# A change to a kernel

A Trainium2 kernel in raw Bass. Each change is traced through the code before it is run; then its result is given, and at the end why.

## The inputs

From the reference program:

~~~python
D_MODEL = 1024
BATCH = 1
SEQ = 1024
DEPTH = 1
DEC_BATCH = 1
DEC_SEQ = 1024
PAST_LEN = 128
GRID_W = 64
MIX_WIDTH = D_MODEL
MLSTM_WIDTH = MIX_WIDTH // 2
MLSTM_HEADS = 4
MLSTM_HEAD_DIM = MLSTM_WIDTH // MLSTM_HEADS
MLSTM_CHUNK = 128
NA_WIDTH = MIX_WIDTH - MLSTM_WIDTH
NA_HEAD_DIM = 64
NA_HEADS = NA_WIDTH // NA_HEAD_DIM
NA_MAX_KH = 8
NA_KW = 16
N_GATE_COLS = 2 * 2 * MLSTM_HEADS
IN_SPLITS = (MLSTM_WIDTH, MLSTM_WIDTH, MLSTM_WIDTH, MLSTM_WIDTH, N_GATE_COLS, NA_WIDTH, NA_WIDTH, NA_WIDTH)
IN_COLS = sum(IN_SPLITS)
IN_SPLIT_POINTS = tuple(int(s) for s in np.cumsum(IN_SPLITS)[:-1])
N_EXPERTS = 16
EC_CAPACITY_FACTOR = 2
D_EXPERT = D_MODEL
N_MOD = 6
RMS_EPS = 1e-6
kernel_name = "hymba_mlstm_natten_ec_encoder"
_drawn_inputs = setup_inputs
def setup_inputs(seed: int = 0) -> dict:
    key = jax.random.key(seed)
    ks = jax.random.split(key, 24)
    nrm = lambda k, shape, s: jax.random.normal(k, shape, jnp.float32) * s
    gain = lambda k, shape: 1.0 + 0.05 * jax.random.normal(k, shape, jnp.float32)
    b_i = nrm(ks[10], (DEPTH, 2, MLSTM_HEADS), 0.1)
    b_f = jnp.linspace(3.0, 6.0, MLSTM_HEADS) + nrm(ks[11], (DEPTH, 2, MLSTM_HEADS), 0.1)
    return {
        'x_prompt': nrm(ks[0], (BATCH, SEQ, D_MODEL), 1.0),
        'x_sample': nrm(ks[1], (DEC_BATCH, DEC_SEQ, D_MODEL), 1.0),
        'c_prompt': nrm(ks[2], (BATCH, D_MODEL), 1.0),
        'c_sample': nrm(ks[3], (DEC_BATCH, D_MODEL), 1.0),
        'w_ada': nrm(ks[4], (DEPTH, D_MODEL, N_MOD * D_MODEL), 0.5 * D_MODEL ** -0.5),
        'b_ada': nrm(ks[5], (DEPTH, N_MOD * D_MODEL), 0.01),
        'g_pre_mix': gain(ks[6], (DEPTH, D_MODEL)),
        'g_post_mix': gain(ks[7], (DEPTH, D_MODEL)),
        'w_in': nrm(ks[8], (DEPTH, D_MODEL, IN_COLS), D_MODEL ** -0.5),
        'b_gates': jnp.stack([b_i, b_f], axis=2),
        'g_mlstm': gain(ks[12], (DEPTH, MLSTM_HEADS, MLSTM_HEAD_DIM)),
        'na_rel_bias': nrm(ks[13], (DEPTH, NA_HEADS, 2 * NA_MAX_KH - 1, 2 * NA_KW - 1), 0.1),
        'w_out': nrm(ks[14], (DEPTH, MIX_WIDTH, D_MODEL), MIX_WIDTH ** -0.5),
        'g_pre_ffn': gain(ks[15], (DEPTH, D_MODEL)),
        'g_post_ffn': gain(ks[16], (DEPTH, D_MODEL)),
        'w_router': nrm(ks[17], (DEPTH, D_MODEL, N_EXPERTS), D_MODEL ** -0.5),
        'w_expert_gate': nrm(ks[18], (DEPTH, N_EXPERTS, D_MODEL, D_EXPERT), D_MODEL ** -0.5),
        'w_expert_up': nrm(ks[19], (DEPTH, N_EXPERTS, D_MODEL, D_EXPERT), D_MODEL ** -0.5),
        'w_expert_down': nrm(ks[20], (DEPTH, N_EXPERTS, D_EXPERT, D_MODEL), D_EXPERT ** -0.5),
    }
def setup_inputs(seed=0):
    import zlib
    import numpy as np
    out = dict(_drawn_inputs(seed))
    spreads = {}
    factors = {'g_post_ffn': 4.048}
    for name, (base, spread) in spreads.items():
        noise = np.random.default_rng([zlib.crc32(name.encode()), seed]).standard_normal(out[name].shape)
        drawn = base * np.exp(spread * noise) if base else spread * noise
        out[name] = __import__('jax').numpy.asarray(drawn.astype(out[name].dtype))
    for name, factor in factors.items():
        out[name] = (out[name] * factor).astype(out[name].dtype)
    return out
~~~

## The kernel

This version passes the check below. Parts that the changes do not touch are left out, as marked.

~~~python
import numpy as np
import concourse.bass as bass
from concourse import mybir
from contextlib import ExitStack
F32 = mybir.dt.float32
F32R = mybir.dt.float32r
U32 = mybir.dt.uint32
ALU = mybir.AluOpType
ACT = mybir.ActivationFunctionType
AX = mybir.AxisListType
P = 128
GROUPS = 2
SEQ = 1024
D = 1024
KC = D // P
TT = SEQ // P
HALF = 512
# ... lines 18 to 23 left out
A_HEADS = 8
A_DIM = 64
GRID_W = 64
N_EXPERTS = 16
# ... lines 28 to 30 left out
ONE = 1
# ... lines 32 to 48 left out
    def part(self, shape, dt=F32):
        n = 1
        for size in shape[1:]:
            n *= size
        cols = self.pool[0:shape[0], self.taken:self.taken + n]
        self.taken += n
        names = "abcd"[:len(shape) - 1]
        cols = cols.rearrange(f"p ({' '.join(names)}) -> p {' '.join(names)}", **dict(zip(names, shape[1:])))
        return cols if dt == F32 else cols.bitcast(dt)
# ... lines 58 to 61 left out
    def soft_sem(self, name):
        self.soft.append(self.nc.alloc_semaphore(f"{self.stage}_{name}"))
        return self.soft[-1]
# ... lines 65 to 76 left out
        self.stream, self.done = stream, 0
# ... lines 78 to 84 left out
UNITS = {"m": ((0, "f"), (1, "f"), (4, "t"), (5, "t")), "n": ((2, "f"), (3, "f"), (6, "t"))}
VOV = {4: 0, 5: 1, 6: 2}
# ... lines 87 to 91 left out
        for part, units in UNITS.items():
# ... lines 93 to 104 left out
    first = [min(b for b, at in enumerate(blocks) if at[1] == h) for h in range(len(halves))]
    return halves, blocks, first, last
HALVES, BLOCKS, FIRST, LAST = proj_plan()
# ... lines 108 to 136 left out
CH = GRID_W // QC
# ... lines 138 to 151 left out
BWD = 32
R = BWD + M_HEADS
# ... lines 154 to 161 left out
def front(nc, io):
    with ExitStack() as ctx:
# ... lines 164 to 168 left out
        def at(name, offset, shape, dt=F32):
# ... lines 170 to 184 left out
        ps = ctx.enter_context(nc.psum_tensor("banks", [P, BANKS, HALF], F32))
        h_hi = at("h_hi", 0, [P, KC, SEQ], F32R)
        h_raw = at("h_raw", 32768, [P, KC, SEQ])
        h_lo = at("h_lo", 32768, [P, KC, SEQ], F32R)
# ... lines 189 to 198 left out
        scale = c.take("scale", [P, GROUPS, KC])
        mhalf = c.take("mhalf", [P, KC])
        ss = c.take("ss", [P, 4, 2])
        mean = c.take("mean", [P, 4])
# ... lines 203 to 266 left out
        qs = c.take("qs", [P, 2, SEQ])
# ... lines 268 to 270 left out
        rows = [c.take("rows0", [P, 3, D])]
# ... lines 272 to 293 left out
        h2 = c.take("h2", [P, 2, D])
# ... lines 295 to 309 left out
        turned, hf_ready, h_ready = sem("turned"), sem("hf_ready"), sem("h_ready")
# ... lines 311 to 321 left out
        rows_stored, cols_turned, cols_ready = sem("rows_stored"), sem("cols_turned"), sem("cols_ready")
# ... lines 323 to 338 left out
        h_turned, hT_ready, l_done, l_ready, e_ready, aff_ready, a_turned, aT_ready = (
            sem(n) for n in ("h_turned", "hT_ready", "l_done", "l_ready", "e_ready", "aff_ready", "a_turned", "aT_ready"))
# ... lines 341 to 359 left out
        ox_view, x1_view, h2_view = tok("x"), tok("x1"), tok("h2")
# ... lines 361 to 380 left out
        def _(sp):
# ... lines 382 to 392 left out
            def store(b):
# ... lines 394 to 405 left out
                else:
                    for i in range(2):
                        n = g * 4 + 2 * half
                        dst = io["vov"][VOV[u], n:n + 2, (2 * a + i) * P:(2 * a + i + 1) * P, :].rearrange("h p n -> p h n")
                        sp.dma_start(dst, stage[:, b % 2, i * QW:(i + 1) * QW].rearrange("p (h n) -> p h n", n=P)).then_inc(stored[b % 2], 16)
            def rows_step(g, k):
# ... lines 412 to 428 left out
                elif k == 10:
                    sp.wait_ge(row_cross, g + 1)
                    for d, at_, _ in HEAD_ROWS:
                        for i, rows_ in enumerate((ms, gm)):
                            dst = io["ends"][g, 2 + i, d * BWD:(d + 1) * BWD, :].rearrange("(h c) a -> h (c a)", c=C)
# ... lines 434 to 871 left out
        def _(act):
# ... lines 873 to 899 left out
            def make_h(q, k):
                g, half = q // 2, q % 2
                cut = slice(half * HALF, (half + 1) * HALF)
# ... lines 903 to 906 left out
                nc.scalar.activation(h_raw[:, k, cut], ps[:, PH, :] if q else h_raw[:, k, cut], ACT.Identity,
                                     scale=scale[:, g, k:k + 1], bias=mods[:, 0, k, g:g + 1]).then_inc(hf_ready, 1)
# ... lines 909 to 928 left out
            def split_o(i):
                c, a = i // 4, i % 4
                act.wait_ge(o_loaded[i], 16)
                cut = (slice(None), slice(2 * a, 2 * a + 2), slice(c * HALF, (c + 1) * HALF))
# ... lines 933 to 948 left out
            def out_squares(src, n):
                for i in range(2):
                    act.drain()
                    nc.scalar.activation(junk[:, :], src[:, i * HALF:(i + 1) * HALF], ACT.Square,
                                         accum_out=o_ss[:, 2 * n + i:2 * n + i + 1]).then_inc(osq_ready, 1)
# ... lines 954 to 1041 left out
            def attention(g):
# ... lines 1043 to 1057 left out
                for n in range(SLOTS + 1):
                    if n >= 2:
                        give(n - 2)
                    if n < SLOTS:
                        w = WIN[n % RB]
                        for hh in range(2):
                            i, at_ = 2 * n + hh, n % 2 * 2 + hh
                            act.wait_ge(sc_ready, 2 * u0 + i + 1)
                            nc.scalar.activation(sc[:, at_, 0:w], sc[:, at_, 0:w], ACT.Exp, scale=-1.0, bias=nmax[:, i % 8:i % 8 + 1],
                                                 accum_out=sums[:, i % 8:i % 8 + 1]).then_inc(exp_ready, 1)
# ... lines 1068 to 1159 left out
        def _(dve):
# ... lines 1161 to 1173 left out
            def split_h(q, k):
                half = q % 2
                dve.wait_ge(hf_ready, KC * q + k + 1)
                cut = slice(half * HALF, (half + 1) * HALF)
# ... lines 1178 to 1236 left out
            def split_o(i):
                c, a = i // 4, i % 4
                dve.wait_ge(o_hi_ready, i + 1)
                cut = (slice(None), slice(2 * a, 2 * a + 2), slice(c * HALF, (c + 1) * HALF))
# ... lines 1241 to 1253 left out
            def make_rows(g):
                dve.wait_ge(rows_loaded[g], 80)
                nc.vector.tensor_tensor(rows[g][:, 0, :], rows[g][:, 0, :], gains[g][:, 0, :], ALU.mult)
                nc.vector.scalar_tensor_tensor(rows[g][:, 1, :], rows[g][:, 1, :], 1.0, gains[g][:, 1, :], ALU.add, ALU.mult).then_inc(rows_made, 1)
                dve.drain()
# ... lines 1259 to 1365 left out
            def attention(g):
# ... lines 1367 to 1374 left out
                for n in range(SLOTS + 1):
                    if n < SLOTS:
# ... lines 1377 to 1382 left out
                        for hh in range(2):
# ... lines 1384 to 1387 left out
                            nc.vector.tensor_tensor_reduce(out=sc[:, at_, 0:w], in0=ps[:, PS + hh, 0:w],
                                                           in1=bias[gr % 2][:, hh, WIN_AT[rb]:WIN_AT[rb] + w], scale=-1.0, scalar=3e38,
                                                           op0=ALU.add, op1=ALU.min, accum_out=nmax[:, i % 8:i % 8 + 1]).then_inc(sc_ready, 1)
                    fill.tick(1)
                    if n < SLOTS:
                        for hh in range(2):
# ... lines 1394 to 1397 left out
                            nc.vector.tensor_scalar(sc[:, at_, 0:w], sc[:, at_, 0:w], rsum[:, i % 8:i % 8 + 1], None, ALU.mult).then_inc(pr_ready, 1)
# ... lines 1399 to 1401 left out
            def mlstm(g):
# ... lines 1403 to 1424 left out
                def finish_head(n, piece):
# ... lines 1426 to 1443 left out
                    elif piece == 2:
                        dve.wait_ge(hb_ready, n + 1)
                        nc.vector.tensor_tensor(h, h, nd[j][:, C:2 * C, 0:M_DIM], ALU.add).then_inc(mhf_ready, 1)
# ... lines 1447 to 1450 left out
                    elif piece == 4:
# ... lines 1452 to 1455 left out
                        nc.vector.tensor_scalar(mss[:, :], mss[:, :], 1.0 / M_DIM, EPS, ALU.mult, ALU.add).then_inc(mmean_ready, 1)
                    else:
                        dve.wait_ge(mr_ready, n + 1)
                        nc.vector.tensor_tensor(og[:, :, :], og[:, :, :], wide(mr[:, :]), ALU.mult).then_inc(hn_ready, 1)
# ... lines 1460 to 1496 left out
        def _(pe):
# ... lines 1498 to 1500 left out
            def turn_x(q, k):
# ... lines 1502 to 1509 left out
                mm.then_inc(turned, 1)
# ... lines 1511 to 1528 left out
            def products(b, u):
                section, hu, a, t = BLOCKS[b]
                g, _, kind = form(b)
                slot = hu % 2
                for k in (2 * u, 2 * u + 1):
                    if b >= 2 and section[0] == "m" and b - SECTION[section][0] in (0, 4):
                        pe.wait_ge(h_ready, KC * (2 * g + t) + k + 1)
                    if kind == "g":
                        for i, part in enumerate(h):
                            for j in range(4):
                                mm = nc.tensor.matmul(ps[32 * j:32 * j + GATES, b % 2, 0:QW], wg[:, k, :], part[:, k, j * QW:(j + 1) * QW].bitcast(F32),
                                                      start=(k == 0 and i == 0), stop=(k == KC - 1 and i == 1))
                    else:
                        for i, (x1, x2) in enumerate(PASSES):
                            start, stop = k == 0 and i == 0, k == KC - 1 and i == 2
                            mm = nc.tensor.matmul(ps[:, b % 2, :], w[x1][:, slot, k, a * P:(a + 1) * P], h[x2][:, k, t * HALF:(t + 1) * HALF], start=start, stop=stop)
                return mm
# ... lines 1546 to 1554 left out
            def stream():
                for k in range(KC):
                    if k % 4 == 0:
                        pe.wait_ge(w_lo_ready, k // 4 + 1)
                    pe.wait_ge(h_ready, k + 1)
# ... lines 1560 to 1602 left out
            def out_y(t, u):
# ... lines 1604 to 1608 left out
                for k in (u % 4 * 2, u % 4 * 2 + 1):
                    if t == 0:
                        pe.wait_ge(o_lo_ready, 4 * half + k // 2 + 1)
                    for i, (m, ww) in enumerate(((mx_hi, o_hi), (mx_hi, o_lo), (mx_lo, o_hi))):
# ... lines 1613 to 1616 left out
            def turn_h2(t, half):
# ... lines 1618 to 1620 left out
                else:
                    need(pe, l_ready, t)
                    need(pe, aT_ready, t - 1)
                    pe.wait_ge(cols_ready, 4)
                for i in range(4):
                    k = half * 4 + i
                    mm = nc.tensor.transpose(ps[:, PX, i * P:(i + 1) * P], h2[:, t % 2, k * P:(k + 1) * P], ident[:, :])
                mm.then_inc(h_turned, 1)
# ... lines 1629 to 1667 left out
            def attention(g):
                u0 = g * SLOTS
                def scores(n):
# ... lines 1671 to 1674 left out
                    for i, (q, k) in enumerate(((q_hi, k_hi), (q_hi, k_lo), (q_lo, k_hi))):
# ... lines 1676 to 1680 left out
                def turn(n):
                    rb = n % RB
                    pe.wait_ge(pr_ready, 2 * (u0 + n) + 2)
                    need(pe, pt_ready, 2 * (u0 + n))
                    for hh in range(2):
                        for k in range(NCH[rb]):
                            k0 = WIN[rb] - CHUNK if k == NCH[rb] - 1 else k * CHUNK
                            mm = nc.tensor.transpose(ps[0:CHUNK, PT + hh, k * P:(k + 1) * P], sc[:, n % 2 * 2 + hh, k0:k0 + CHUNK], ident[:, :])
                    mm.then_inc(p_turned, 1)
# ... lines 1690 to 1703 left out
                for n in range(SLOTS + 1):
# ... lines 1705 to 1707 left out
                    if n >= 1:
                        turn(n - 1)
# ... lines 1710 to 1712 left out
            def mlstm(g):
# ... lines 1714 to 1750 left out
                def step(n, i):
# ... lines 1752 to 1760 left out
                    for d, k in ((0, i), (1, C - 1 - i)):
                        mm = nc.tensor.matmul(ps[:, PAB[i % 2], d * V1:(d + 1) * V1], E[j][:, d, k * P:(k + 1) * P], v1[j][:, k, :], start=True, stop=(i == 0))
                        if i:
                            mm = nc.tensor.matmul(ps[:, PAB[i % 2], d * V1:(d + 1) * V1], qs[:, d, k * P:(k + 1) * P], cst[:, i % 2, d, :], start=False, stop=True)
# ... lines 1765 to 1779 left out
                for n in range(n0, n1):
                    for i in range(C):
                        if i + 2 < C:
                            state(n, i + 1)
                        step(n, i)
# ... lines 1785 to 1813 left out
def experts(nc, io):
    NE = N_EXPERTS
    R = GROUPS * NE
    ROUNDS = CAP // 8
    PIECE = 2
    NP = KC // PIECE
    GATE, UP, DOWN = range(3)
    ZEROS = GROUPS * TT
# ... lines 1822 to 1829 stand in the diff
    mats = [io[f"w_expert_{n}"].rearrange("e (q a p) n -> e q p a n", p=P, a=PIECE) for n in ("gate", "up", "down")]
    with ExitStack() as ctx:
        s = Space(nc, ctx, "moe", words=21 * P)
        ident = s.part([P, P])
        aff = s.part([R, SEQ])
        left = s.part([R, SEQ])
        gate = s.part([R, CAP])
        index = s.part([R, CAP], U32)
        index_f = s.part([R, CAP])
        row0 = s.part([R, 1])
        gate_c = s.part([P, R])
        index_c = s.part([P, R], U32)
        zero = s.sb("zero", [P, D])
# ... lines 1843 to 1849 stand in the diff
        wf = s.sb("wf", [P, NP, PIECE, D])
        w_hi = s.sb("w_hi", [P, NP, PIECE, D], F32R)
        w_lo = s.sb("w_lo", [P, NP, PIECE, D], F32R)
        xe = s.sb("xe", [P, GROUPS, D])
        x_hi = s.sb("x_hi", [P, 2, GROUPS, KC, P], F32R)
        x_lo = s.sb("x_lo", [P, 2, GROUPS, KC, P], F32R)
        hid = s.sb("hid", [P, GROUPS, D])
        h_hi = s.sb("h_hi", [P, GROUPS, KC, P], F32R)
        h_lo = s.sb("h_lo", [P, GROUPS, KC, P], F32R)
        ye = s.sb("ye", [P, GROUPS, D])
        rows = s.sb("rows", [P, GROUPS, D])
        fy = s.sb("fy", [P, 2, D])
        fx = s.sb("fx", [P, 2, D])
        acc = s.ps("acc", [P, 2, BK, HALF])
# ... lines 1864 to 1867 left out
        cols_ready = s.sem("cols_ready")
        w_loaded = s.sems("w_loaded", NP)
        w_hi_ready = s.sem("w_hi_ready")
        w_lo_ready = s.sem("w_lo_ready")
        piece_done = s.sem("piece_done")
        gcol_ready = s.sem("gcol_ready")
        gathered = s.soft_sem("gathered")
        x_turned = s.sem("x_turned")
        x_hi_ready = s.sem("x_hi_ready")
        x_ready = s.sem("x_ready")
        silu_ready = s.sem("silu_ready")
        hid_ready = s.sem("hid_ready")
        h_turned = s.sem("h_turned")
        h_hi_ready = s.sem("h_hi_ready")
        h_ready = s.sem("h_ready")
        ye_ready = s.sem("ye_ready")
        added = s.soft_sem("added")
# ... lines 1885 to 1891 stand in the diff
            if step == GATE:
                at = 0 if isinstance(e, int) and e == 0 else 3 * e - 1
            elif step == UP:
                at = 3 * e + 1
            else:
                at = 3 * e + (2 if isinstance(e, int) and e == NE - 1 else 3)
            return at * NP + q
        def over_experts(eng, body):
            with eng.Fori(0, FIRST // 2) as i:
                for j in range(2):
                    body(i * 2 + j, j)
# ... lines 1903 to 1909 stand in the diff
        def _(sp):
            sp.dma_start(aff[:, :], io["aff"].rearrange("g e t -> (g e) t")).then_inc(a_loaded, 16)
            def load(e, step, first=False):
                for q in range(NP):
                    if not first:
                        sp.wait_ge(w_lo_ready, ONE + piece(e, step, q) - NP + 1)
                    sp.dma_start(wf[:, q, :, :], mats[step][e, q]).then_inc(w_loaded[q], 16)
            load(0, GATE, True)
            def body(e, j):
                load(e, UP)
                if isinstance(e, int) and e == FIRST:
                    for g in range(GROUPS):
                        sp.dma_start(rows[:, g, :], mod_row[g, GATE2:GATE2 + 1, :].to_broadcast([P, D])).then_inc(rows_loaded, 16)
                    sp.dma_start(fy[:, 0, :], io["g_post_ffn"].to_broadcast([P, D])).then_inc(rows_loaded, 16)
                if not is_last(e):
                    load(e + 1, GATE)
                load(e, DOWN)
            over_experts(sp, body)
        @block.gpsimd
        def _(pool):
            nc.gpsimd.memset(zero[:, :], 0.0)
            nc.gpsimd.memset(row0[:, :], float(SEQ))
            nc.gpsimd.memset(mhalf[:, :], -0.5)
            identity(nc, pool, ident)
            pool.drain()
            nc.gpsimd.affine_select(out=row0[:, :], in_=row0[:, :], compare_op=ALU.is_ge, fill=0.0, base=-NE,
                                    pattern=[[0, 1]], channel_multiplier=1).then_inc(ready, 1)
            for t in range(ZEROS):
                pool.dma_start(io["y"][t * P:(t + 1) * P, :], zero[:, :]).then_inc(added, 16)
            pool.wait_ge(cols_ready, ONE + 2)
            by_expert = lambda t, e: t[:, :].rearrange("p (g e) -> p g e", g=GROUPS)[:, :, bass.ds(e, 1)].squeeze(2)
# ... lines 1941 to 1958 stand in the diff
            def load_unit(n):
                j = n % 2
                g, t, e = units[n]
                if n >= 2:
                    pool.wait_ge(out_stored[j], 16 * (n // 2))
                if t is not None:
# ... lines 1965 to 1975 stand in the diff
            def store_unit(n):
                j = n % 2
# ... lines 1978 to 1987 stand in the diff
                ns = window(e)
                if ns:
                    if ns[0] == 0:
                        pool.wait_ge(rows_made, 1)
                    pool.wait_ge(added, (ZEROS + e * GROUPS) * 16)
# ... lines 1993 to 1998 stand in the diff
                            store_unit(n)
# ... lines 2000 to 2011 stand in the diff
        @block.scalar
        def _(act):
            def split(e, step, qs=range(NP), first=False):
                for q in qs:
                    n = piece(e, step, q)
                    act.wait_ge(w_loaded[q], ONE + piece(e, step, 0) * (16 // NP) + 16)
# ... lines 2018 to 2025 stand in the diff
            def silu(e, j, first=False):
                act.wait_ge(piece_done, ONE + piece(e, GATE, NP))
                if not first:
                    act.wait_ge(h_turned, ONE + e * BK)
                for b in range(BK):
# ... lines 2031 to 2041 stand in the diff
                j = n % 2
                if n < LAST:
                    act.wait_ge(fy_loaded[j], 16 * (n // 2 + 1))
# ... lines 2045 to 2051 stand in the diff
            silu(0, 0, True)
# ... lines 2053 to 2079 stand in the diff
        @block.vector
        def _(dve):
            dve.wait_ge(a_loaded, ONE + 16)
            src = aff
            for r in range(ROUNDS):
                c = slice(8 * r, 8 * r + 8)
                nc.vector.max(gate[:, c], src[:, :])
                dve.drain()
# ... lines 2088 to 2092 left out
            dve.wait_ge(ready, ONE + 1)
            nc.vector.tensor_copy(index_f[:, :], index[:, :])
            dve.drain()
            nc.vector.tensor_scalar(index_f[:, :], index_f[:, :], row0[:, :], None, ALU.add).then_inc(top_ready, 1)
            dve.wait_ge(top_turned, ONE + 1)
            nc.vector.tensor_copy(gate_c[:, :], acc[:, 0, 0, 0:R]).then_inc(cols_ready, 1)
            nc.vector.tensor_copy(index_c[:, :], acc[:, 0, 0, R:2 * R]).then_inc(cols_ready, 1)
            def split(e, step, qs=range(NP)):
# ... lines 2101 to 2114 stand in the diff
                dve.wait_ge(y_sq, n + 1)
                nc.vector.tensor_scalar(y_ss[:, n % 2:n % 2 + 1], y_ss[:, n % 2:n % 2 + 1], 1.0 / D, EPS, ALU.mult, ALU.add).then_inc(y_mean, 1)
# ... lines 2117 to 2137 stand in the diff
            split(0, UP)
# ... lines 2139 to 2184 stand in the diff
            pe.wait_ge(top_ready, ONE + 1)
# ... lines 2186 to 2204 stand in the diff
                    mm.then_inc(done, 1)
            def turn_x(e, j, first=False):
                pe.wait_ge(gathered, (e + 1) * GROUPS * 16)
# ... lines 2208 to 2234 stand in the diff
                        ("gates_t", [GROUPS, GATES, SEQ]), ("nmx", [GROUPS, 2, M_HEADS, SEQ]), ("sint", [GROUPS, 2, M_HEADS, SEQ]),
                        ("sold", [GROUPS, 2, M_HEADS, SEQ // P]), ("ends", [GROUPS, 4, 64, 1]),
                        ("mix_t", [GROUPS, KC, P, SEQ]), ("x1", [GROUPS * SEQ, D]), ("h2", [GROUPS * SEQ, D]),
                        ("aff", [GROUPS, N_EXPERTS, SEQ]), ("y", [GROUPS * SEQ, D])):
        io[name] = nc.dram_tensor(f"scratch_{name}", shape, F32, kind="Internal").ap()
    front(nc, io)
    experts(nc, io)
def na_windows(rel_bias):
    flat = np.concatenate([rel_bias.reshape(-1), np.full(1, NEG, rel_bias.dtype)])
    rows, kh, kw = SEQ // GRID_W, 8, 16
# ... lines 2245 to 2248 left out
    for head in range(A_HEADS):
        parts = []
        for half in range(2):
            for block in range(4):
# ... lines 2253 to 2255 left out
                r0, c0 = np.clip(qr - kh // 2, 0, rows - kh), np.clip(qc - kw // 2, 0, GRID_W - kw)
                inside = (kr >= r0) & (kr < r0 + kh) & (kc >= c0) & (kc < c0 + kw)
                at = (head * (2 * kh - 1) + kr - qr + kh - 1) * (2 * kw - 1) + kc - qc + kw - 1
                parts.append(np.where(inside, at, flat.size - 1))
        heads.append(np.concatenate(parts, 1))
    at = np.stack(heads).reshape(A_HEADS // 2, 2, P, 2, -1).transpose(0, 2, 1, 3, 4)
    return flat[at]
def kernel(**inputs):
# ... lines 2264 to 2267 left out
    q_m, k_m, v_m, o_m, gates, q_n, k_n, v_n = np.split(w_in, [MW, 2 * MW, 3 * MW, 4 * MW, 4 * MW + GATES, 5 * MW + GATES, 6 * MW + GATES], axis=1)
# ... lines 2269 to 2294 left out
    io = {name[3:]: nc.dram_tensor(name, value.shape, mybir.dt.from_np(value.dtype), kind="ExternalInput").ap()
          for name, value in arrays.items()}
    io["out"] = nc.dram_tensor("out", [GROUPS * SEQ, D], F32, kind="ExternalOutput").ap()
# ... lines 2298 to 2300 left out
~~~

## The check

Each version is built for the chip and then run in the instruction-level simulator with its race detector on. The run must end, and the outputs must be finite and agree with the reference within bounds. A version can fail by a data race, a semaphore race, a deadlock, NaN or inf, wrong values, a read of memory that it has not written, or a refusal by the build. The simulator fills memory that was never written with NaN and refuses most reads of bytes that still belong to an earlier tile. The race detector takes semaphore waits and drains, with what follows from them, as order. Queue order serves between TensorE's matmuls and transposes, except in the row-tile case below; on another engine it does not order a compute instruction's write after an earlier compute instruction's read, whatever the distance. It also counts as data races, when nothing orders them, two engines on one PSUM bank and 32-partition quadrant, reads included; two matmuls from different row tiles of one tiling mode into one bank and quadrant; and two Pool instructions in which different Q7 cores both read or both write the same 16 partitions, the cores being counted from each operand's start partition. A wait on an engine's compute instruction covers its earlier compute instructions. Most reads of SBUF or PSUM bytes last written under another tensor's name are refused, padding included.

## Change 1, to the kernel above

~~~diff
--- before.py
+++ after.py
@@ -1822,8 +1822,13 @@
     BK = 4
     FIRST, UNITS = 8, 4
     units = [(t // TT, t, None) for t in range(GROUPS * TT)]
-    units += [(g, None, e) for e in range(FIRST + 1, NE) for g in range(GROUPS)]
-    TILES, LAST = GROUPS * TT, len(units) - GROUPS
+    units += [(0, None, 9), (1, None, 11), (0, None, 10), (1, None, 12)]
+    units += [(0, None, 11), (1, None, 13), (0, None, 12), (0, None, 13)]
+    units += [(0, None, 14), (1, None, 14)]
+    LAST = len(units)
+    units += [(g, None, NE - 1) for g in range(GROUPS)]
+    assert all(e < FIRST + 1 + n // UNITS for n, (g, t, e) in enumerate(units[:LAST]) if t is None)
+    assert all((g, None, e) in units for g in range(GROUPS) for e in range(FIRST + 2 * g + 1, NE))
     tok = lambda name: io[name].rearrange("(t p) n -> t p n", p=P)
     y_view, x1_view, out_view = tok("y"), tok("x1"), tok("out")
     mod_row = io["mod"].rearrange("g (m n) -> g m n", n=D)
@@ -1843,7 +1848,6 @@
         idx_in = s.part([P, 2, GROUPS], U32)
         idx_out = s.part([P, 2, GROUPS], U32)
         gcol = s.part([P, 2, GROUPS])
-        row_ids = s.part([P, 2], U32)
         mhalf = s.part([P, 1])
         y_ss = s.part([P, 2])
         y_r = s.part([P, 2])
@@ -1885,7 +1889,8 @@
         rows_loaded, rows_made, y_sq, y_mean, y_root, out_ready = (
             s.soft_sem(n) for n in ("rows_loaded", "rows_made", "y_sq", "y_mean", "y_root", "out_ready"))
         fy_loaded, fx_loaded, out_stored = ([s.soft_sem(f"{n}{j}") for j in range(2)] for n in ("fy_loaded", "fx_loaded", "out_stored"))
-        y_whole = s.soft_sem("y_whole")
+        y_whole, half_done = s.soft_sem("y_whole"), s.soft_sem("half_done")
+        last_loaded = [[s.soft_sem(f"last_{n}{g}") for g in range(GROUPS)] for n in "yx"]
         s.start()
         block = ctx.enter_context(nc.Block())
         def piece(e, step, q):
@@ -1903,7 +1908,11 @@
             for e in range(FIRST, NE):
                 body(e, e % 2)
         def window(e):
-            return range(UNITS * (e - FIRST - 1), UNITS * (e - FIRST)) if isinstance(e, int) and e > FIRST else range(0)
+            return range(UNITS * (e - FIRST - 1), min(LAST, UNITS * (e - FIRST))) if isinstance(e, int) and e > FIRST else range(0)
+        def result_of(n):
+            return (fy[:, n % 2, :], fx[:, n % 2, :]) if n < LAST else (xe[:, n - LAST, :], ye[:, n - LAST, :])
+        def col(e, g):
+            return slice(g * NE + e, g * NE + e + 1)
         def is_last(e, n=1):
             return isinstance(e, int) and e >= NE - n
         @block.sync
@@ -1941,18 +1950,25 @@
             def gather(e, j, first=False):
                 if not first:
                     pool.wait_ge(x_turned, ONE + e * BK)
-                nc.gpsimd.tensor_copy(idx_in[:, j, :], by_expert(index_c, e))
-                pool.drain()
+                if not isinstance(e, int):
+                    nc.gpsimd.tensor_copy(idx_in[:, j, :], by_expert(index_c, e))
+                    pool.drain()
                 for g in range(GROUPS):
-                    pool.indirect_dma_start(xe[:, g, :], None, io["h2"], bass.IndirectOffsetOnAxis(ap=idx_in[:, j, g:g + 1], axis=0)).then_inc(gathered, 16)
+                    at = index_c[:, col(e, g)] if isinstance(e, int) else idx_in[:, j, g:g + 1]
+                    pool.indirect_dma_start(xe[:, g, :], None, io["h2"], bass.IndirectOffsetOnAxis(ap=at, axis=0)).then_inc(gathered, 16)
             def scatter(e, j):
-                nc.gpsimd.tensor_copy(gcol[:, j, :], by_expert(gate_c, e)).then_inc(gcol_ready, 1)
+                if not isinstance(e, int):
+                    nc.gpsimd.tensor_copy(gcol[:, j, :], by_expert(gate_c, e)).then_inc(gcol_ready, 1)
+                    pool.wait_ge(ye_ready, ONE + (e + 1) * GROUPS)
+                    pool.wait_ge(added, (ZEROS + e * GROUPS) * 16)
+                    nc.gpsimd.tensor_copy(idx_out[:, j, :], by_expert(index_c, e))
+                    pool.drain()
                 for g in range(GROUPS):
-                    pool.wait_ge(ye_ready, ONE + e * GROUPS + g + 1)
-                    pool.wait_ge(added, (ZEROS + e * GROUPS + g) * 16)
-                    nc.gpsimd.tensor_copy(idx_out[:, j, g:g + 1], index_c[:, bass.ds(e + g * NE, 1)])
-                    pool.drain()
-                    pool.indirect_dma_start(io["y"], bass.IndirectOffsetOnAxis(ap=idx_out[:, j, g:g + 1], axis=0), ye[:, g, :], None,
+                    at = index_c[:, col(e, g)] if isinstance(e, int) else idx_out[:, j, g:g + 1]
+                    if isinstance(e, int):
+                        pool.wait_ge(added, (ZEROS + e * GROUPS) * 16)
+                        pool.wait_ge(ye_ready, ONE + e * GROUPS + g + 1)
+                    pool.indirect_dma_start(io["y"], bass.IndirectOffsetOnAxis(ap=at, axis=0), ye[:, g, :], None,
                                             compute_op=ALU.add).then_inc(added, 16)
             gather(0, 0, True)
             gather(1, 1)
@@ -1965,11 +1981,14 @@
                     pool.dma_start(fy[:, j, :], y_view[t]).then_inc(fy_loaded[j], 16)
                     pool.dma_start(fx[:, j, :], x1_view[t]).then_inc(fx_loaded[j], 16)
                 else:
-                    nc.gpsimd.tensor_copy(row_ids[:, j:j + 1], index_c[:, g * NE + e:g * NE + e + 1])
-                    pool.drain()
-                    at = bass.IndirectOffsetOnAxis(ap=row_ids[:, j:j + 1], axis=0)
+                    at = bass.IndirectOffsetOnAxis(ap=index_c[:, col(e, g)], axis=0)
                     pool.indirect_dma_start(fy[:, j, :], None, io["y"], at).then_inc(fy_loaded[j], 16)
                     pool.indirect_dma_start(fx[:, j, :], None, io["x1"], at).then_inc(fx_loaded[j], 16)
+            def load_last(g):
+                y_rows, x_rows = result_of(LAST + g)
+                at = bass.IndirectOffsetOnAxis(ap=index_c[:, col(NE - 1, g)], axis=0)
+                pool.indirect_dma_start(y_rows, None, io["y"], at).then_inc(last_loaded[0][g], 16)
+                pool.indirect_dma_start(x_rows, None, io["x1"], at).then_inc(last_loaded[1][g], 16)
             def root(n):
                 pool.wait_ge(y_mean, n + 1)
                 nc.gpsimd.tensor_tensor(y_r[:, n % 2:n % 2 + 1], y_ss[:, n % 2:n % 2 + 1], mhalf[:, :], ALU.pow).then_inc(y_root, 1)
@@ -1978,10 +1997,13 @@
                 g, t, e = units[n]
                 pool.wait_ge(out_ready, n + 1)
                 if t is not None:
-                    pool.dma_start(out_view[t], fx[:, j, :]).then_inc(out_stored[j], 16)
+                    pool.dma_start(out_view[t], result_of(n)[1]).then_inc(out_stored[j], 16)
                 else:
-                    pool.wait_ge(out_stored[1 - j], 16 * ((n + 1) // 2))
-                    pool.indirect_dma_start(io["out"], bass.IndirectOffsetOnAxis(ap=row_ids[:, j:j + 1], axis=0), fx[:, j, :], None).then_inc(out_stored[j], 16)
+                    pool.wait_ge(out_stored[j], 16 * (n // 2))
+                    if units[n - 1][0] == g:
+                        pool.wait_ge(out_stored[1 - j], 16 * ((n + 1) // 2))
+                    at = bass.IndirectOffsetOnAxis(ap=index_c[:, col(e, g)], axis=0)
+                    pool.indirect_dma_start(io["out"], at, result_of(n)[1], None).then_inc(out_stored[j], 16)
             def body(e, j):
                 if not is_last(e, 2):
                     gather(e + 2, j)
@@ -1993,6 +2015,10 @@
                     for half in (ns[0:2], ns[2:4]):
                         for n in half:
                             load_unit(n)
+                        if is_last(e) and half:
+                            pool.wait_ge(x_turned, ONE + (e + 1) * BK)
+                            for g in range(GROUPS):
+                                load_last(g)
                         for n in half:
                             root(n)
                         for n in half:
@@ -2000,12 +2026,8 @@
                 if not is_last(e):
                     scatter(e, j)
             over_experts(pool, body)
-            nc.gpsimd.tensor_copy(gcol[:, (NE - 1) % 2, :], by_expert(gate_c, NE - 1)).then_inc(gcol_ready, 1)
-            for n in range(LAST, LAST + GROUPS):
-                load_unit(n)
             for n in range(LAST, LAST + GROUPS):
                 root(n)
-            for n in range(LAST, LAST + GROUPS):
                 store_unit(n)
             for j in range(2):
                 pool.wait_ge(out_stored[j], 16 * (len(units) // 2))
@@ -2018,8 +2040,8 @@
                     if not first:
                         act.wait_ge(piece_done, ONE + n - NP + 1)
                     nc.scalar.activation(w_hi[:, q, :, :], wf[:, q, :, :], ACT.Copy).then_inc(w_hi_ready, 1)
-            def turned_out(e, dst, turned, done):
-                for b in range(BK):
+            def turned_out(e, dst, turned, done, bs=range(BK)):
+                for b in bs:
                     act.wait_ge(turned, ONE + e * BK + b + 1)
                     bank = acc[:, dst[1], b, :].rearrange("p (k t) -> p k t", t=P)
                     nc.scalar.activation(dst[0][:, b // 2, b % 2 * 4:b % 2 * 4 + 4, :], bank, ACT.Copy).then_inc(done, 1)
@@ -2031,11 +2053,14 @@
                     nc.scalar.activation(hid[:, b // 2, b % 2 * HALF:(b % 2 + 1) * HALF], acc[:, j, b, :], ACT.Silu).then_inc(silu_ready, 1)
             def weigh(e, j):
                 act.wait_ge(piece_done, ONE + piece(e, DOWN, NP))
-                act.wait_ge(gcol_ready, ONE + e + 1)
+                if isinstance(e, int):
+                    act.wait_ge(cols_ready, ONE + 2)
+                else:
+                    act.wait_ge(gcol_ready, ONE + e + 1)
                 act.wait_ge(added, (ZEROS + e * GROUPS) * 16)
                 for b in range(BK):
                     a = nc.scalar.activation(ye[:, b // 2, b % 2 * HALF:(b % 2 + 1) * HALF], acc[:, j, b, :], ACT.Copy,
-                                             scale=gcol[:, j, b // 2:b // 2 + 1])
+                                             scale=gate_c[:, col(e, b // 2)] if isinstance(e, int) else gcol[:, j, b // 2:b // 2 + 1])
                     if b % 2:
                         a.then_inc(ye_ready, 1)
             def square(n):
@@ -2045,7 +2070,7 @@
                 else:
                     act.wait_ge(y_whole, n - LAST + 1)
                 act.drain()
-                nc.scalar.activation(zero[:, :], fy[:, j, :], ACT.Square, accum_out=y_ss[:, j:j + 1]).then_inc(y_sq, 1)
+                nc.scalar.activation(zero[:, :], result_of(n)[0], ACT.Square, accum_out=y_ss[:, j:j + 1]).then_inc(y_sq, 1)
             split(0, GATE, first=True)
             turned_out(0, (x_hi[:, 0], 0), x_turned, x_hi_ready)
             split(0, UP)
@@ -2053,27 +2078,29 @@
             def body(e, j):
                 ns = window(e)
                 if is_last(e):
-                    for n in ns[0:2]:
+                    split(e, DOWN, range(0, 2))
+                    turned_out(e, (h_hi, j), h_turned, h_hi_ready, range(0, 2))
+                    split(e, DOWN, range(2, 3))
+                    for n in ns:
                         square(n)
-                    split(e, DOWN)
+                    split(e, DOWN, range(3, NP))
+                    turned_out(e, (h_hi, j), h_turned, h_hi_ready, range(2, BK))
                 else:
                     split(e + 1, GATE, range(0, 2))
                     turned_out(e + 1, (x_hi[:, 1 - j], 1 - j), x_turned, x_hi_ready)
+                    split(e + 1, GATE, range(2, NP))
+                    split(e, DOWN, range(0, 1))
                     for n in ns[0:2]:
                         square(n)
-                    split(e + 1, GATE, range(2, NP))
-                    split(e, DOWN, range(0, 2))
+                    split(e, DOWN, range(1, 2))
+                    turned_out(e, (h_hi, j), h_turned, h_hi_ready)
+                    split(e, DOWN, range(2, NP))
+                    silu(e + 1, 1 - j)
+                    split(e + 1, UP, range(0, 2))
                     for n in ns[2:4]:
                         square(n)
-                turned_out(e, (h_hi, j), h_turned, h_hi_ready)
-                if not is_last(e):
-                    split(e, DOWN, range(2, NP))
-                    silu(e + 1, 1 - j)
-                    split(e + 1, UP)
+                    split(e + 1, UP, range(2, NP))
                     weigh(e, j)
-                else:
-                    for n in ns[2:4]:
-                        square(n)
             over_experts(act, body)
             for n in range(LAST, LAST + GROUPS):
                 square(n)
@@ -2101,14 +2128,17 @@
                 for q in qs:
                     dve.wait_ge(w_hi_ready, ONE + piece(e, step, q) + 1)
                     nc.vector.tensor_tensor(w_lo[:, q, :, :], wf[:, q, :, :], w_hi[:, q, :, :].bitcast(F32), ALU.subtract).then_inc(w_lo_ready, 1)
-            def turned_out(e, hi, lo, j, hi_ready, done):
-                for b in range(BK):
+            def turned_out(e, hi, lo, j, hi_ready, done, bs=range(BK)):
+                for b in bs:
                     dve.wait_ge(hi_ready, ONE + e * BK + b + 1)
                     part = lambda t: t[:, b // 2, b % 2 * 4:b % 2 * 4 + 4, :].rearrange("p k t -> p (k t)")
                     nc.vector.tensor_tensor(part(lo), acc[:, j, b, :], part(hi).bitcast(F32), ALU.subtract).then_inc(done, 1)
-            def multiply(e, j):
-                dve.wait_ge(piece_done, ONE + piece(e, UP, NP))
-                for b in range(BK):
+            def multiply(e, j, bs=range(BK)):
+                if bs[-1] < BK - 1:
+                    dve.wait_ge(half_done, 1)
+                else:
+                    dve.wait_ge(piece_done, ONE + piece(e, UP, NP))
+                for b in bs:
                     part = hid[:, b // 2, b % 2 * HALF:(b % 2 + 1) * HALF]
                     nc.vector.tensor_tensor(part, part, acc[:, j, b, :], ALU.mult).then_inc(hid_ready, 1)
             def mean(n):
@@ -2117,21 +2147,24 @@
             def result(n):
                 j = n % 2
                 dve.wait_ge(y_root, n + 1)
-                nc.vector.scalar_tensor_tensor(fy[:, j, :], fy[:, j, :], y_r[:, j:j + 1], rows[:, units[n][0], :], ALU.mult, ALU.mult)
+                y_rows, x_rows = result_of(n)
+                nc.vector.scalar_tensor_tensor(y_rows, y_rows, y_r[:, j:j + 1], rows[:, units[n][0], :], ALU.mult, ALU.mult)
                 dve.drain()
-                dve.wait_ge(fx_loaded[j], 16 * (n // 2 + 1))
-                nc.vector.tensor_tensor(fx[:, j, :], fx[:, j, :], fy[:, j, :], ALU.add).then_inc(out_ready, 1)
+                if n < LAST:
+                    dve.wait_ge(fx_loaded[j], 16 * (n // 2 + 1))
+                else:
+                    dve.wait_ge(last_loaded[1][n - LAST], 16)
+                nc.vector.tensor_tensor(x_rows, x_rows, y_rows, ALU.add).then_inc(out_ready, 1)
             def make_rows():
                 dve.wait_ge(rows_loaded, 16 * (GROUPS + 1))
                 for g in range(GROUPS):
                     a = nc.vector.tensor_tensor(rows[:, g, :], rows[:, g, :], fy[:, 0, :], ALU.mult)
                 a.then_inc(rows_made, 1)
             def add_last(g, j):
-                n = LAST + g
-                dve.wait_ge(fy_loaded[n % 2], 16 * (n // 2 + 1))
+                dve.wait_ge(last_loaded[0][g], 16)
                 for h in range(2):
-                    cut = slice(h * HALF, (h + 1) * HALF)
-                    a = nc.vector.scalar_tensor_tensor(fy[:, n % 2, cut], acc[:, j, 2 * g + h, :], gcol[:, j, g:g + 1], fy[:, n % 2, cut], ALU.mult, ALU.add)
+                    part = xe[:, g, h * HALF:(h + 1) * HALF]
+                    a = nc.vector.scalar_tensor_tensor(part, acc[:, j, 2 * g + h, :], gate_c[:, col(NE - 1, g)], part, ALU.mult, ALU.add)
                 a.then_inc(y_whole, 1)
             split(0, GATE)
             turned_out(0, x_hi[:, 0], x_lo[:, 0], 0, x_hi_ready, x_ready)
@@ -2139,46 +2172,47 @@
             def body(e, j):
                 ns = window(e)
                 if is_last(e):
+                    multiply(e, j, range(0, 2))
+                    split(e, DOWN, range(0, 2))
+                    turned_out(e, h_hi, h_lo, j, h_hi_ready, h_ready, range(0, 2))
+                    multiply(e, j, range(2, BK))
+                    split(e, DOWN, range(2, 3))
+                    for n in ns:
+                        mean(n)
+                    split(e, DOWN, range(3, NP))
+                    turned_out(e, h_hi, h_lo, j, h_hi_ready, h_ready, range(2, BK))
+                    for n in ns:
+                        result(n)
+                else:
+                    split(e + 1, GATE, range(0, 2))
+                    turned_out(e + 1, x_hi[:, 1 - j], x_lo[:, 1 - j], 1 - j, x_hi_ready, x_ready)
+                    split(e + 1, GATE, range(2, NP))
+                    multiply(e, j)
+                    split(e, DOWN, range(0, 1))
                     for n in ns[0:2]:
                         mean(n)
-                    split(e, DOWN, range(0, 2))
+                    split(e, DOWN, range(1, 2))
+                    turned_out(e, h_hi, h_lo, j, h_hi_ready, h_ready)
                     for n in ns[0:2]:
                         result(n)
                     split(e, DOWN, range(2, NP))
-                    multiply(e, j)
-                else:
-                    split(e + 1, GATE, range(0, 2))
-                    turned_out(e + 1, x_hi[:, 1 - j], x_lo[:, 1 - j], 1 - j, x_hi_ready, x_ready)
-                    for n in ns[0:2]:
-                        mean(n)
-                    split(e + 1, GATE, range(2, 3))
-                    for n in ns[0:2]:
-                        result(n)
-                    split(e + 1, GATE, range(3, NP))
-                    multiply(e, j)
-                    split(e, DOWN, range(0, 2))
+                    if isinstance(e, int) and e == FIRST:
+                        make_rows()
+                    split(e + 1, UP, range(0, 2))
                     for n in ns[2:4]:
                         mean(n)
-                turned_out(e, h_hi, h_lo, j, h_hi_ready, h_ready)
-                if is_last(e):
                     for n in ns[2:4]:
-                        mean(n)
-                for n in ns[2:4]:
-                    result(n)
-                if not is_last(e):
-                    split(e, DOWN, range(2, NP))
-                    if isinstance(e, int) and e == FIRST:
-                        make_rows()
-                    split(e + 1, UP)
+                        result(n)
+                    split(e + 1, UP, range(2, NP))
             over_experts(dve, body)
-            dve.wait_ge(piece_done, ONE + piece(NE - 1, DOWN, NP))
-            dve.wait_ge(gcol_ready, ONE + NE)
             for g in range(GROUPS):
+                if g < GROUPS - 1:
+                    dve.wait_ge(half_done, 2)
+                else:
+                    dve.wait_ge(piece_done, ONE + piece(NE - 1, DOWN, NP))
                 add_last(g, (NE - 1) % 2)
-            for n in range(LAST, LAST + GROUPS):
-                mean(n)
-            for n in range(LAST, LAST + GROUPS):
-                result(n)
+                mean(LAST + g)
+                result(LAST + g)
         @block.tensor
         def _(pe):
             pe.wait_ge(ready, ONE + 1)
@@ -2186,19 +2220,22 @@
             nc.tensor.transpose(acc[:, 0, 0, 0:R], gate[:, :], ident[0:R, 0:R])
             nc.tensor.transpose(acc[:, 0, 0, R:2 * R], index_f[:, :], ident[0:R, 0:R]).then_inc(top_turned, 1)
             pe.wait_ge(cols_ready, ONE + 2)
-            def products(e, step, j, hi, lo, qs=range(NP)):
+            def products(e, step, j, hi, lo, qs=range(NP), bs=range(BK)):
                 for q in qs:
                     pe.wait_ge(w_lo_ready, ONE + piece(e, step, q) + 1)
-                    for b in range(BK):
+                    for b in bs:
                         g, h = b // 2, b % 2
                         for a in range(PIECE):
                             k = q * PIECE + a
                             for i, (x, w) in enumerate(((hi, w_hi), (hi, w_lo), (lo, w_hi))):
                                 mm = nc.tensor.matmul(acc[:, j, b, :], x[:, g, k, :], w[:, q, a, h * HALF:(h + 1) * HALF],
                                                       start=(k == 0 and i == 0), stop=(k == KC - 1 and i == 2))
-                    mm.then_inc(piece_done, 1)
-            def turn(rows, j, done):
-                for b in range(BK):
+                    if bs[-1] == BK - 1:
+                        mm.then_inc(piece_done, 1)
+                    elif q == NP - 1:
+                        mm.then_inc(half_done, 1)
+            def turn(rows, j, done, bs=range(BK)):
+                for b in bs:
                     for k in range(4):
                         c = (b % 2) * 4 + k
                         mm = nc.tensor.transpose(acc[:, j, b, k * P:(k + 1) * P], rows[:, b // 2, c * P:(c + 1) * P], ident[:, :])
@@ -2208,27 +2245,37 @@
                 if not first:
                     pe.wait_ge(ye_ready, ONE + (e - 1) * GROUPS)
                 turn(xe, j, x_turned)
-            def turn_h(e, j):
-                pe.wait_ge(hid_ready, ONE + e * BK + BK)
-                turn(hid, j, h_turned)
+            def turn_h(e, j, bs=range(BK)):
+                pe.wait_ge(hid_ready, ONE + e * BK + bs[-1] + 1)
+                turn(hid, j, h_turned, bs)
             turn_x(0, 0, True)
             pe.wait_ge(x_ready, ONE + BK)
             products(0, GATE, 0, x_hi[:, 0], x_lo[:, 0])
             def body(e, j):
                 first, second = range(0, 2), range(2, NP)
                 pe.wait_ge(silu_ready, ONE + e * BK + BK)
-                products(e, UP, j, x_hi[:, j], x_lo[:, j], first)
-                if not is_last(e):
+                if is_last(e):
+                    bs = [range(2 * g, 2 * g + 2) for g in range(GROUPS)]
+                    products(e, UP, j, x_hi[:, j], x_lo[:, j], bs=bs[0])
+                    products(e, UP, j, x_hi[:, j], x_lo[:, j], first, bs[1])
+                    turn_h(e, j, bs[0])
+                    products(e, UP, j, x_hi[:, j], x_lo[:, j], second, bs[1])
+                    pe.wait_ge(h_ready, ONE + e * BK + 2)
+                    products(e, DOWN, j, h_hi, h_lo, first, bs[0])
+                    turn_h(e, j, bs[1])
+                    products(e, DOWN, j, h_hi, h_lo, second, bs[0])
+                    pe.wait_ge(h_ready, ONE + e * BK + BK)
+                    products(e, DOWN, j, h_hi, h_lo, bs=bs[1])
+                else:
+                    products(e, UP, j, x_hi[:, j], x_lo[:, j], first)
                     turn_x(e + 1, 1 - j)
-                products(e, UP, j, x_hi[:, j], x_lo[:, j], second)
-                if not is_last(e):
+                    products(e, UP, j, x_hi[:, j], x_lo[:, j], second)
                     pe.wait_ge(x_ready, ONE + e * BK + 2 * BK)
                     products(e + 1, GATE, 1 - j, x_hi[:, 1 - j], x_lo[:, 1 - j], first)
-                turn_h(e, j)
-                if not is_last(e):
+                    turn_h(e, j)
                     products(e + 1, GATE, 1 - j, x_hi[:, 1 - j], x_lo[:, 1 - j], second)
-                pe.wait_ge(h_ready, ONE + e * BK + BK)
-                products(e, DOWN, j, h_hi, h_lo)
+                    pe.wait_ge(h_ready, ONE + e * BK + BK)
+                    products(e, DOWN, j, h_hi, h_lo)
             over_experts(pe, body)
 def layer(nc, io):
     for name, shape in (("mod", [GROUPS, N_MOD * D]), ("qk_t", [4, D, SEQ]), ("vov", [3, KC, SEQ, P]),
~~~

### Trace

1. The hunks in order.
   - `units` becomes a hand list: 16 tiles, 10 expert units, LAST = 26, and two final units 26 and 27.
   - `row_ids` goes. `half_done` and four `last_loaded` semaphores come.
   - `window` is clipped to LAST. `result_of` and `col` are new.
   - `gather`, `scatter` and the unit loads use `index_c[:, col(e, g)]` directly for static `e`.
   - `scatter` no longer waits between groups.
   - `load_last` fills `xe` and `ye`. `store_unit` has new waits.
   - ACT: `turned_out` gets `bs`, `weigh` reads `gate_c`, and the order in `body` moves.
   - DVE: `multiply` and `turned_out` get `bs`, `add_last` works on `xe`, and the order moves.
   - PE: `products`, `turn` and `turn_h` get `bs`, and the last expert is split by group.

2. Are the unit values complete? Unit n is loaded in expert 9 + n//4, after `pool.wait_ge(added, (ZEROS + e * GROUPS) * 16)`.
   - Group 0 tiles 0-3 hold experts 0..8 and tiles 4-7 hold 0..9, so experts from 9 must be redone. The list has 9..15 for group 0.
   - Group 1 tiles 8-11 load at expert 11 with 0..10, so redoing starts at 11. The list has 11..15.
   - Unit 16 (0,9) loads at 13; 23 (0,13) at 14; 25 (1,14) at 15. Each expert is below its loading expert, so the first assert holds; the lists 9..15 and 11..15 meet the second.
   - Within a group the experts rise with n, so a row's last write comes from its highest expert and contains every earlier one.

3. Can two stores to the same rows of `out` overlap? The waits are `out_stored[j]` at `16 * (n // 2)` and, if unit n-1 has the same group, the other parity at `16 * ((n + 1) // 2)`.
   - n = 16: even stores 0..14 are done. Odd group 0 tiles are covered because `load_unit(17)`, issued before this store, waits `out_stored[1]` at 128.
   - n = 17: `load_unit(16)` covers the even tiles.
   - n = 18 to 22: group 0 sits on even n and group 1 on odd n, so the own-parity wait is enough.
   - n = 23: unit 22 is group 0, and the wait is 192 on even, stores 0..22. n = 24: the wait is 192 on odd, stores 1..23.
   - n = 26: even at 208; odd store 23 was waited for at n = 24. n = 27: odd at 208.
   - The final wait is 224 on each, 14 stores each. Same-row stores are all ordered.

4. Two groups' stores, and the two scatters of one expert, may now be in flight together. `row0` is 0 for the first 16 partitions and 1024 for the rest, so the groups touch rows 0-1023 and 1024-2047. One expert's indices come from one top-k, so they do not repeat. The Trainium skill's warning on accumulating DMAs concerns the same bytes, and these are different bytes. Whether the detector takes an indirect DMA by its actual rows the printed lines do not show; this stays a residual risk. Waits on `added` are only for full totals, so no partial count can satisfy one.

5. Direct indices: `index_c` is [P, R] U32, written by DVE before `cols_ready`, and the pool waits `ONE + 2`. The slice is [128,1], like `idx_in[:, j, g:g+1]`. It is never rewritten, so `row_ids` loses nothing. For symbolic `e` the copy into `idx_out` follows `added` for all earlier experts, so the old offsets have been consumed, and `pool.drain()` follows it.

6. `gcol_ready` now counts only experts 0..7. The waits left are in `weigh` for symbolic `e`; static `e` waits `cols_ready`. The DVE wait at the end went together with the increment. Counts match.

7. `load_last` writes `xe` and `ye`. Is anything still reading them? The wait `ONE + 64` on `x_turned` covers all 16 experts' transposes of `xe`. `ye` was last read by scatter(14); the pool waited `added` for (16 + 30) * 16 at the head of this window. ACT's `weigh(14)` preceded that scatter, and expert 15 has no `weigh`. `y` is complete through 14. Closed.

8. A middle trip, e = 13, for deadlock.
   - ACT: GATE(14) 0-1, x out, GATE 2-3, DOWN(13) 0, squares 16 and 17, DOWN 1, h out, DOWN 2-3, silu(14), UP(14) 0-1, squares 18 and 19, UP 2-3, weigh.
   - DVE follows the same order; PE does UP 0-1, turn_x, UP 2-3, GATE 0-1, turn_h, GATE 2-3, DOWN.
   - DOWN 0 needs GATE 0 consumed, which PE does before `turn_h`. `turn_h` needs `multiply`, which precedes the DVE mean.
   - Squares need pool loads, which need `x_turned` for 14, issued by PE after UP 0-1, and scatter(12).
   - The second load needs stores 16 and 17's `out_ready`-side progress, and DVE results 16 and 17 wait for pool roots and for their `fx` loads. Stores 18 and 19 need results before UP 2-3 on DVE. No cycle.

9. Last trip, e = 15, j = 1.
   - PE runs UP on banks 0-1 (`half_done` 1), then UP 0-1 on banks 2-3, then `turn_h` after `hid_ready` 1+62. DVE multiplies banks 0-1 while PE writes 2-3: different banks.
   - DOWN 0-1 on ACT needs `piece_done` for UP 0-1, raised by the second half only, so both halves have read the weights.
   - PE then does UP 2-3, waits `h_ready` 1+62, and DOWN 0-1 on banks 0-1. DVE gives that `h_ready` before `multiply(2..3)`.
   - `turn_h` for banks 2-3 waits `hid_ready` 1+64; DVE's `multiply` needs only UP complete.
   - DOWN 2-3 needs the ACT and DVE splits around units 24 and 25, whose loads depend on scatter(14), which is earlier. `range(24, 26)[2:4]` is empty, and `and half` skips it.
   - ACT's h out for banks 2-3 follows the second turn, then PE finishes DOWN with `h_ready` 1+64.

10. Tail. `add_last(0)` reads banks 0-1 after `half_done` 2, while PE is on 2-3. It takes one PSUM input, `xe` and a [P,1] fp32 scalar, which is legal. `xe` is written under its own name by `load_last`, awaited through `last_loaded[0][g]`. ACT's square waits `y_whole`; mean, root and result follow by semaphores, and `ye` waits `last_loaded[1]`. `y_ss[:, 0]` was last read by root(24), and DVE passed `y_root` for it before `add_last`. Pool's root 26, store 26, root 27, store 27 agree with the DVE order.

11. Other buffers: `fy[:, 0]` for `make_rows` is guarded by `rows_made`; `fx` reload by `out_stored`; `gate_c` on DVE is behind `cols_ready`, PE and `half_done`. Part space shrinks. Five semaphores are added; the total in use stands in left-out lines.

12. Weighing: no fault is found. The riskiest new access is `load_last` into `xe` and `ye`, closed by `pool.wait_ge(x_turned, ONE + (e + 1) * BK)` and the `added` wait. The overlapping scatters to disjoint rows remain the main doubt; were they to fail, it would be as a data race. The forecast is a pass.

Verdict before the run: it passes the check (chance of passing: 73 in 100).

### Result

The version passed the check. It also gave the right result on a Trainium2 chip.

## Why change 1 passed

A near version failed with a semaphore race:

~~~text
SemaphoreRace: Activation (I-17034) waits for semaphore $130 moe_fy_loaded0 >= 208, which can be met by Pool (I-16114) (incremented it to 208) and also by Pool (I-16128) (incremented it to 224): on hardware the wait may pass after either.
~~~

From that version to this one (the hunks that bear on the fault; one other is left out):

~~~diff
--- before.py
+++ after.py
@@ -1891,4 +1891,5 @@
         fy_loaded, fx_loaded, out_stored = ([s.soft_sem(f"{n}{j}") for j in range(2)] for n in ("fy_loaded", "fx_loaded", "out_stored"))
         y_whole, half_done = s.soft_sem("y_whole"), s.soft_sem("half_done")
+        last_loaded = [[s.soft_sem(f"last_{n}{g}") for g in range(GROUPS)] for n in "yx"]
         s.start()
         block = ctx.enter_context(nc.Block())
@@ -1972,14 +1976,18 @@
                 j = n % 2
                 g, t, e = units[n]
-                y_rows, x_rows = result_of(n)
-                if 2 <= n < LAST:
+                if n >= 2:
                     pool.wait_ge(out_stored[j], 16 * (n // 2))
                 if t is not None:
-                    pool.dma_start(y_rows, y_view[t]).then_inc(fy_loaded[j], 16)
-                    pool.dma_start(x_rows, x1_view[t]).then_inc(fx_loaded[j], 16)
+                    pool.dma_start(fy[:, j, :], y_view[t]).then_inc(fy_loaded[j], 16)
+                    pool.dma_start(fx[:, j, :], x1_view[t]).then_inc(fx_loaded[j], 16)
                 else:
                     at = bass.IndirectOffsetOnAxis(ap=index_c[:, col(e, g)], axis=0)
-                    pool.indirect_dma_start(y_rows, None, io["y"], at).then_inc(fy_loaded[j], 16)
-                    pool.indirect_dma_start(x_rows, None, io["x1"], at).then_inc(fx_loaded[j], 16)
+                    pool.indirect_dma_start(fy[:, j, :], None, io["y"], at).then_inc(fy_loaded[j], 16)
+                    pool.indirect_dma_start(fx[:, j, :], None, io["x1"], at).then_inc(fx_loaded[j], 16)
+            def load_last(g):
+                y_rows, x_rows = result_of(LAST + g)
+                at = bass.IndirectOffsetOnAxis(ap=index_c[:, col(NE - 1, g)], axis=0)
+                pool.indirect_dma_start(y_rows, None, io["y"], at).then_inc(last_loaded[0][g], 16)
+                pool.indirect_dma_start(x_rows, None, io["x1"], at).then_inc(last_loaded[1][g], 16)
             def root(n):
                 pool.wait_ge(y_mean, n + 1)
@@ -2010,6 +2018,6 @@
                         if is_last(e) and half:
                             pool.wait_ge(x_turned, ONE + (e + 1) * BK)
-                            for n in range(LAST, LAST + GROUPS):
-                                load_unit(n)
+                            for g in range(GROUPS):
+                                load_last(g)
                         for n in half:
                             root(n)
@@ -2143,5 +2151,8 @@
                 nc.vector.scalar_tensor_tensor(y_rows, y_rows, y_r[:, j:j + 1], rows[:, units[n][0], :], ALU.mult, ALU.mult)
                 dve.drain()
-                dve.wait_ge(fx_loaded[j], 16 * (n // 2 + 1))
+                if n < LAST:
+                    dve.wait_ge(fx_loaded[j], 16 * (n // 2 + 1))
+                else:
+                    dve.wait_ge(last_loaded[1][n - LAST], 16)
                 nc.vector.tensor_tensor(x_rows, x_rows, y_rows, ALU.add).then_inc(out_ready, 1)
             def make_rows():
@@ -2151,6 +2162,5 @@
                 a.then_inc(rows_made, 1)
             def add_last(g, j):
-                n = LAST + g
-                dve.wait_ge(fy_loaded[n % 2], 16 * (n // 2 + 1))
+                dve.wait_ge(last_loaded[0][g], 16)
                 for h in range(2):
                     part = xe[:, g, h * HALF:(h + 1) * HALF]
~~~

The weak place is the early loading of the final units. `load_last` issues its gathers after the loads of units 24 and 25 are issued and `x_turned` is awaited, with no wait for either unit to be squared or stored.

The near version did this with `load_unit(n)` under `if 2 <= n < LAST`, so unit 26 skipped the `out_stored` wait and incremented `fy_loaded[0]` again. `square(24)` waits for 16 * (24 // 2 + 1) = 208. Unit 24 brings that semaphore to 208 and unit 26 to 224, the two numbers in the message. I-16114 and I-16128 are likely those two loads.

The rule comes from the message: a wait must not be open to an increment that is ordered neither after the wait nor after the increments it counts. The Trainium skill's DMA page gives the hardware reason: two DMAs in flight on one semaphore can fill each other's count, so each in-flight slot needs its own.

Here `last_loaded = [[s.soft_sem(f"last_{n}{g}")` gives each final gather its own semaphore, waited once for 16. Ordinary units keep `if n >= 2:` with `pool.wait_ge(out_stored[j], 16 * (n // 2))`, so load n follows store n - 2 and the wait on its load. The kernel before the change loaded its final units through that same wait.

The trace in hindsight. Step 1 is loose in saying that `scatter` no longer waits between groups: it no longer waits for the earlier group's scatter, but for static `e` the `ye_ready` wait of each group remains. Recounted: 208 at units 26 and 27, 224 at the end, 1+62 and 1+64 for the last expert, (16 + 30) * 16 before `load_last`, and five added semaphores all agree with the code.

Steps 7 and 10 decided the tail: `xe` and `ye` are free, and `last_loaded` is awaited. Neither asked why the final loads need semaphores apart from `fy_loaded` and `fx_loaded`, which is where the near version broke.

The result settles for the checker step 4's doubt about two scatters in flight and step 11's unseen semaphore total; the chip run gave the right result too.

To carry over. When a DMA load is moved ahead of the waits that paced its semaphore, check whether an earlier load on that semaphore is still awaited. If so, the early load needs its own semaphore, or the old wait or another order that puts it after that wait or after the earlier load's increment, or else the wait must be for the full total of both loads.
